# A change to a kernel

A Trainium2 kernel in raw Bass. Each change is traced through the code before it is run; then its result is given, and at the end why.

## The inputs

From the reference program:

~~~python
D_MODEL = 1024
BATCH = 1
SEQ = 256
DEPTH = 2
HEAD_DIM = 64
ROT_DIM = HEAD_DIM // 4
ROPE_THETA = 500000.0
NORM_EPS = 1e-6
MIX_WIDTH = D_MODEL
S5_WIDTH = MIX_WIDTH // 2
S5_GROUP = 16
S5_GROUPS = S5_WIDTH // S5_GROUP
S5_STATE = 64
MOBA_WIDTH = MIX_WIDTH - S5_WIDTH
MOBA_HEADS = MOBA_WIDTH // HEAD_DIM
MOBA_BLOCK = 256
MOBA_TOPK = 3
MOBA_QCHUNK = 32
EVEN_SPLITS = (S5_WIDTH, MOBA_WIDTH, MOBA_WIDTH, MOBA_WIDTH)
EVEN_PROJ = sum(EVEN_SPLITS)
RWKV_WIDTH = MIX_WIDTH // 2
RWKV_HEADS = RWKV_WIDTH // HEAD_DIM
RWKV_W_LORA = 64
RWKV_A_LORA = 64
RWKV_G_LORA = 128
RWKV_GN_EPS = 64e-5
RWKV_SPLITS = (RWKV_WIDTH, RWKV_WIDTH, RWKV_WIDTH, RWKV_W_LORA, RWKV_A_LORA, RWKV_G_LORA)
RWKV_PROJ = sum(RWKV_SPLITS)
DSA_WIDTH = MIX_WIDTH - RWKV_WIDTH
DSA_HEADS = DSA_WIDTH // HEAD_DIM
DSA_IDX_HEADS = 4
DSA_IDX_DIM = HEAD_DIM
DSA_TOPK = 256
DSA_QBLOCK = 128
DSA_SPLITS = (DSA_WIDTH, HEAD_DIM, HEAD_DIM, DSA_IDX_HEADS * DSA_IDX_DIM, DSA_IDX_DIM, DSA_IDX_HEADS)
~~~

The reference program's inputs, by name, type and shape:

~~~text
x: float32 [1, 256, 1024]
e_norm_mix: float32 [1, 1024]
e_w_in: float32 [1, 1024, 2048]
s5_a_re: float32 [1, 32, 64]
s5_a_im: float32 [1, 32, 64]
s5_log_dt: float32 [1, 32]
s5_b_re: float32 [1, 32, 64, 16]
s5_b_im: float32 [1, 32, 64, 16]
s5_c_re: float32 [1, 32, 16, 64]
s5_c_im: float32 [1, 32, 16, 64]
s5_d: float32 [1, 512]
s5_glu_w: float32 [1, 512, 512]
s5_glu_b: float32 [1, 512]
e_w_out: float32 [1, 1024, 1024]
e_norm_ffn: float32 [1, 1024]
ffn_w_gate: float32 [1, 1024, 2816]
ffn_w_up: float32 [1, 1024, 2816]
ffn_w_down: float32 [1, 2816, 1024]
o_norm_mix: float32 [1, 1024]
o_w_in: float32 [1, 1024, 2756]
rwkv_mu: float32 [1, 1792]
rwkv_w0: float32 [1, 512]
rwkv_w_up: float32 [1, 64, 512]
rwkv_a0: float32 [1, 512]
rwkv_a_up: float32 [1, 64, 512]
rwkv_g_up: float32 [1, 128, 512]
rwkv_k_k: float32 [1, 512]
rwkv_k_a: float32 [1, 512]
rwkv_r_k: float32 [1, 8, 64]
rwkv_ln_w: float32 [1, 512]
rwkv_ln_b: float32 [1, 512]
o_w_out: float32 [1, 1024, 1024]
o_norm_ffn: float32 [1, 1024]
moe_router: float32 [1, 1024, 8]
moe_w_gate: float32 [1, 8, 1024, 3584]
moe_w_up: float32 [1, 8, 1024, 3584]
moe_w_down: float32 [1, 8, 3584, 1024]
final_norm: float32 [1024]
~~~

## The kernel

This version passes the check below. Parts that the changes do not touch are left out, as marked.

~~~python
import math
from contextlib import ExitStack
import numpy as np
import concourse.bass as bass
from concourse import mybir
D, T, P = 1024, 256, 128
KD, NT = D // P, T // P
HD, HEADS = 64, 8
MW = HEADS * HD
KM = MW // P
G5, C5, N5 = 32, 16, 64
R5, LC = G5 // 2, 4
N4 = T // LC
FFN, FFE, NE = 2816, 3584, 8
FB = 512
# ... lines 16 to 24 left out
SLOTS = 7
# ... lines 26 to 115 left out
def trunk(nc, a, consts_dram, out):
    f32, i32 = mybir.dt.float32, mybir.dt.int32
    ALU, ACT, AX = mybir.AluOpType, mybir.ActivationFunctionType, mybir.AxisListType.X
    ADD, SUB, MUL = ALU.add, ALU.subtract, ALU.mult
    v, act_, pe_ = nc.vector, nc.scalar, nc.tensor
# ... lines 121 to 124 left out
    def sem(name):
        if name not in sems:
            sems[name] = ctx.enter_context(nc.semaphore(name))
        return sems[name]
    STEPS = {"s5_prep": ["s5_raw", "pcol_first", "s5_angle", "s5p_ready", "sq0_summed", "s5_turns", "s5_powers", "s5_b", "u_scaled", "s5_gt",
                         "frac_ready", "h_ready", "s5_states", "out_hi0", "out_hi1", "glu_raw"],
# ... lines 131 to 140 stand in the diff
    f32r = mybir.dt.float32r
    spans = [("ring", PAIR_SLOTS * KD * FB), ("ring2", (SLOTS - PAIR_SLOTS) * KD * FB), ("arena", ARENA), ("yT", KD * T)]
    with ExitStack() as views:
        ring_r, ring2_r, arena_r, yT_r = (views.enter_context(nc.sbuf_tensor(n + "_r", [P, w], f32r)) for n, w in spans)
    ring, ring2, arena, yT_flat = (sb(n, w) for n, w in spans)
# ... lines 146 to 149 left out
    xnT = sb("xnT", KD * T)[:, :].rearrange("p (k t) -> p k t", k=KD)
    yT = yT_flat[:, :].rearrange("p (k t) -> p k t", k=KD)
    pcol = sb("pcol", NVEC)
    bank = [ctx.enter_context(nc.psum_tensor(f"bank{i}", [P, 512], f32)) for i in range(8)]
    def C(name):
        o, n = coff[name]
        return con[:, o:o + n]
    def col(name, i):
        return pcol[:, VOFF[name] + i:VOFF[name] + i + 1]
    def carve(base, start, sizes):
        got, at = {}, start
        for name, n in sizes:
            got[name] = base[:, at:at + n]
            at += n
        return got, at
    def slot(s, w=KD * FB):
        buf, at = (ring, s) if s < PAIR_SLOTS else (ring2, s - PAIR_SLOTS)
        return buf[:, at * KD * FB:at * KD * FB + w]
# ... lines 168 to 215 left out
    NFFN = 7
    NODD, NOUT = ([n for n in range(NB0) if nblocks[n][0] == name][0] for name in ("o_w_in", "o_w_out"))
    NH0 = 2 * (NOUT - NFFN)
    slot_sem = [sem(f"slot{i}_loaded") for i in range(SLOTS)]
    slot_of = [n if n < NFFN else 3 + (n - NFFN) % 4 for n in range(NB0)]
    loads_of = [slot_of[:n + 1].count(slot_of[n]) for n in range(NB0)]
# ... lines 222 to 224 left out
    used_when += [(sem("lo_done" if n < NWHOLE else "pair_used"), 2 * (n - NFFN) + 2) for n in range(NFFN, NOUT)]
# ... lines 226 to 228 left out
    H_ODD = 2 * (NODD - NFFN)
# ... lines 230 to 232 left out
    def odd_ready(p):
# ... lines 234 to 236 left out
        return sem("pair_used"), H_ODD + 2 * q + 2
    def shift_place(i):
        return 0 if i == 6 else i + 1
    def pair(h, w=2048):
# ... lines 241 to 264 left out
    def flat(ap):
        return ap.rearrange("p a b -> p (a b)")
# ... lines 267 to 271 left out
    L1, end = carve(arena, 0, L1_LAYOUT)
# ... lines 273 to 275 left out
    sc, end = carve(ring, 0, [("Em", KM * T), ("KK", KM * T), ("A", KM * T), ("T", MW), ("Z", MW),
                              ("lw", KM * T), ("L", KM * T), ("tmp", KM * T), ("U", MW), ("S", MW // 2), ("Slam", MW // 2)])
    assert end <= 2 * KD * FB
    after_attention, end = carve(arena, 14 * T, [("TT", MW), ("Vt", MW), ("Kt", MW), ("Bt", MW), ("At", MW), ("GV", MW),
# ... lines 280 to 286 stand in the diff
    Vd = L1["Vd"].rearrange("p (t c) -> p t c", t=NT)
    wi = L1["wi"].rearrange("p (t c) -> p t c", t=NT)
    md = L1["md"].rearrange("p (t c) -> p t c", t=NT)
    relu = L1["relu"].rearrange("p (h c) -> p h c", h=4)
    st8 = L1["st8"].rearrange("p (a h) -> p a h", a=4)
    lw, Lc, Em, KK, Ag, tmp4, rk = (x.rearrange("p (k t) -> p k t", k=KM) for x in (
        sc["lw"], sc["L"], sc["Em"], sc["KK"], sc["A"], sc["tmp"], L1["rk"]))
# ... lines 294 to 307 stand in the diff
    bon = L1["bon"].rearrange("p (t h) -> p t h", t=NT)
    Sc, Slam = (sc[n].rearrange("p (f n) -> p f n", f=KM) for n in ("S", "Slam"))
    y_rest = ring2_r[:, 3 * KD * FB:3 * KD * FB + KM * T].rearrange("p (k t) -> p k t", k=KM)
    y_rounded = yT_r[:, 0:KM * T].rearrange("p (k t) -> p k t", k=KM)
    def odd_out_parts(b):
        o = (slot_of[NOUT + b] - PAIR_SLOTS) * KD * FB
        return pair(2)[b], ring2_r[:, o:o + 2048]
# ... lines 315 to 358 left out
    lg, e1, e2, t16, sel, gate, rank = (MO[n].rearrange("p (t e) -> p t e", t=NT) for n in (
# ... lines 360 to 367 left out
    for c_ in range(NWC):
# ... lines 369 to 375 left out
    def expert_place(it, j):
        s = EXPERT_SLOTS[j % SLOTS]
        return slot(s), slot_sem[s], 16 * (NEB // SLOTS) * it + 16 * (slot_of.count(s) + j // SLOTS + 1)
# ... lines 379 to 386 left out
    UNITS = KM * NT
# ... lines 388 to 393 left out
    def _(sp):
        s5_in = sem("s5_loaded")
        def s5_eigenvalues():
            for i, name in enumerate(["s5_a_re", "s5_a_im"]):
                sp.dma_start(small[i], a[name][0].rearrange("(r s) p -> r (s p)", s=2)).then_inc(sem("s5_a_loaded"), 16)
            sp.dma_start(small[2][:, 0:2], a["s5_log_dt"][0].rearrange("(r s) -> r s", s=2)).then_inc(
# ... lines 400 to 405 left out
        def s5_outputs():
            for m, name in enumerate(["s5_c_re", "s5_c_im"]):
                sp.dma_start(Craw[:, m], a[name][0].rearrange("(k g) c p -> (g c) k p", k=4)).then_inc(
# ... lines 409 to 412 left out
        sp.dma_start(con[:, 0:NHEAD], consts_dram[:, 0:NHEAD]).then_inc(sem("consts_loaded"), 16)
# ... lines 414 to 416 left out
        sp.dma_start(pre["vecs"][0:rows, :], a[gain][0].rearrange("(n p) -> n p", p=P)).then_inc(sem("s5_a_loaded"), 16)
        x_columns(1).then_inc(sem("x_in_Y_out"), 16)
        for n, (name, c, w) in enumerate(nblocks):
            if n == 0:
                sp.dma_start(view(0)[:, 0:4, :], src_of(name, c, w)[:, 0:4, :]).then_inc(sem("w0_first"), 16)
                sp.dma_start(view(0)[:, 4:KD, :], src_of(name, c, w)[:, 4:KD, :]).then_inc(slot_sem[0], 16)
                sp.dma_start(con[:, NHEAD:NFIRST], consts_dram[:, NHEAD:NFIRST]).then_inc(sem("more_consts_loaded"), 16)
                s5_inputs()
                continue
            if n == 2:
                s5_outputs()
                sp.dma_start(con[:, NFIRST:], consts_dram[:, NFIRST:]).then_inc(sem("all_consts_loaded"), 16)
            if n in (5, 6):
                sp.wait_ge(*step("s5_states"))
                sp.wait_ge(*step("K_done"))
            if loads_of[n] > 1:
                sp.wait_ge(*used_when[max(m for m in range(n) if slot_of[m] == slot_of[n])])
            sp.dma_start(view(n), src_of(name, c, w)).then_inc(slot_sem[slot_of[n]], 16)
        def load_block(e, j):
# ... lines 436 to 445 left out
            sp.dma_start(w.rearrange("p (k n) -> p k n", k=src.shape[1]), src).then_inc(loaded, 16)
        def load_expert(it, e):
            for j in range(NEB):
                sp.wait_ge(sem("block_used"), NEB * it + j - SLOTS + 1)
# ... lines 450 to 456 stand in the diff
        for j in (3, 4, 5, 6):
            sp.wait_ge(*used_when[NOUT + min(j - 3, 1)])
            load_block(0, j)
        for j in range(SLOTS, NEB):
            sp.wait_ge(sem("block_used"), j - SLOTS + 1)
# ... lines 462 to 464 left out
        sp.wait_ge(*step("work_ready"))
# ... lines 466 to 469 left out
        for t in range(NT):
            for i in range(2):
                half_d = slice(D // 2 * i, D // 2 * i + D // 2)
                sp.wait_ge(sem("y_final"), 2 * t + i + 1)
                sp.dma_start(out[0, t * P:t * P + P, half_d], htok[:, t, half_d]).then_inc(sem("out_stored"), 16)
        sp.wait_ge(sem("out_stored"), 16 * NT * 2)
    @block.gpsimd
    def _(pool):
        pl = nc.gpsimd
        chain = [0]
        def link(ins):
            chain[0] += 1
            ins.then_inc(sem("pool_chain"), 1)
            pool.wait_ge(sem("pool_chain"), chain[0])
        pl.memset(pre["Bz"], 0.0).then_inc(step("s5_zero")[0], 1)
        pool.wait_ge(*step("tilde_done"))
# ... lines 486 to 493 left out
        for t in range(NT):
            pool.wait_ge(sem("mk_raw"), t + 1)
            pool.wait_ge(sem("T_ready"), 2 * t + 2)
            mk = tile_of[t]["MK"].rearrange("p (h x) -> p h x", h=HEADS)
            pl.tensor_tensor(mk, mk, pair_mask[:, None, :].to_broadcast([P, HEADS, P]), MUL).then_inc(
                sem("mk_ready"), 1)
        pool.wait_ge(*step("sparse0_copied"))
        pl.tensor_tensor(hT[:, :, 0:P], hT[:, :, 0:P], sparse_out.rearrange("p (k n) -> p k n", k=KD), ADD).then_inc(
            step("sparse_added")[0], 1)
        pool.wait_ge(*step("bon_copied"))
# ... lines 504 to 509 stand in the diff
                                  bon[:, t, :, None].to_broadcast([P, HEADS, HD]), MUL))
            link(pl.tensor_tensor(own["P2"], own["P2"], L1["lnb"], ADD))
            pl.tensor_tensor(own["P2"], own["P2"], own["gs"], MUL).then_inc(step(f"p2_ready{t}")[0], 1)
# ... lines 513 to 537 left out
    def _(act):
# ... lines 539 to 548 left out
        def link(ins):
            chain[0] += 1
            ins.then_inc(sem("act_chain"), 1)
# ... lines 552 to 568 left out
        for i in range(4):
            act_.activation(flat(xnT[:, 2 * i:2 * i + 2, :]), flat(hT[:, 2 * i:2 * i + 2, :]), ACT.Square).then_inc(
# ... lines 571 to 674 left out
                act.wait_ge(sem("pair_used"), h - 2)
# ... lines 676 to 697 left out
        def split_xn(m, i):
            act.wait_ge(sem("xn_done"), 2 * m + i + 1)
            act.wait_ge(sem("pair_used"), FIRST_HALF[m] + i + 1)
            act_.activation(flat(XHI[m][:, 4 * i:4 * i + 4, :]), flat(xnT[:, 4 * i:4 * i + 4, :]), ACT.Copy).then_inc(
# ... lines 702 to 712 left out
        for h in range(3, 2 * len(ffn_steps) + 3):
            kind, c = ffn_steps[(h - 4) // 2] if h >= 4 and h % 2 == 0 else ("", 0)
            if kind == "gate":
                w = min(FB, FFN - c * FB) // P
                act.wait_ge(sem("pair_used"), h - 2)
# ... lines 718 to 726 left out
            if kind == "up":
                w = min(FB, FFN - c * FB) // P
                act.wait_ge(sem("hprod_done"), c + 1)
                if c >= 2:
                    act.wait_ge(sem("pair_used"), 2 * ffn_steps.index(("down", c - 2)) + 2)
# ... lines 732 to 759 left out
        def odd_attention(u):
            attention(u, UNITS, p0, L1["pT"], lambda w: yT[:, KM + w % KM, w // KM * P:w // KM * P + P])
# ... lines 762 to 764 left out
        act_.activation(shf[0:64, 12, :], shf[0:64, 12, :], ACT.Tanh).then_inc(sem("lora_in"), 1)
        act_.activation(shf[:, 13, :], shf[:, 13, :], ACT.Sigmoid).then_inc(sem("lora_in"), 1)
# ... lines 767 to 779 left out
        for dst, name in ((L1["lnw"], "rwkv_ln_w"), (L1["lnb"], "rwkv_ln_b")):
            act.dma_start(dst, a[name][0:1, :].to_broadcast([P, MW])).then_inc(sem("lora_loaded"), 16)
# ... lines 782 to 786 left out
        act.wait_ge(*step("kk_raw"))
        act_.activation(flat(tmp4), flat(KK), ACT.Square).then_inc(step("kk_sq")[0], 1)
        act.wait_ge(*step("kk_ss"))
        act_.activation(L1["st8"][:, 0:16], bank[3][:, 0:16], ACT.Sqrt).then_inc(step("kk_norm")[0], 1)
        act.wait_ge(*step("L_done"))
        act_.activation(flat(Em), flat(Lc), ACT.Exp, scale=-DECAY)
        act_.activation(flat(Lc), flat(Lc), ACT.Exp, scale=DECAY)
        act_.activation(flat(lw), flat(lw), ACT.Exp, scale=DECAY).then_inc(step("exps_done")[0], 1)
# ... lines 795 to 797 left out
        def kk_wide():
            act.wait_ge(*step("kk_inv"))
            act_.activation(sc["tmp"].rearrange("p (i d) -> p i d", d=HD),
                            L1["st8"][:, 0:16][:, :, None].to_broadcast([P, 16, HD]), ACT.Copy).then_inc(
                step("kk_wide")[0], 1)
        def sparse_copy():
            act.wait_ge(*step("sparse0_done"))
            act.wait_ge(sem("shifted"), 7)
# ... lines 806 to 828 stand in the diff
                last = act_.activation(MK[t][:, :, j, :, :], bank[4 + j][:, :].rearrange("p (f m n) -> p f m n", f=KM, m=2),
                                       ACT.Copy)
            last.then_inc(sem("mk_raw"), 1)
        def token_copy(t, i):
            act.wait_ge(sem("tok_T"), 4 * t + i + 1)
            act_.activation(tile_of[t][("Vt", "Kt", "Bt", "At")[i]], bank[6 + i % 2][:, :], ACT.Copy).then_inc(
                sem("tok_copied"), 1)
        def state_reader_copy(t):
            act.wait_ge(*step(f"WT{t}"))
            for ci in range(2):
                act_.activation(WT[t][:, ci], bank[ci][:, 0:T].rearrange("p (f n) -> p f n", f=KM), ACT.Copy).then_inc(
                    sem("WT_copied"), 1)
        def update_copy(c):
            t, R = c // 2, slice(CHUNK * (c % 2), CHUNK * (c % 2) + CHUNK)
            act.wait_ge(*((sem("U_done"), c) if c else (sem("U0_done"), 1)))
            act_.activation(sc["U"][R, 0:T], Ubank[t][0][R, :], ACT.Copy).then_inc(sem("U_copied"), 1)
        def group_std(t):
            act.wait_ge(sem("ya_done"), t + 1)
            act_.activation(sc["yb"], sc["ya"], ACT.Square).then_inc(sem("ya_squared"), 1)
            act.wait_ge(sem("gn_var"), t + 1)
# ... lines 849 to 854 stand in the diff
        token_copy(1, 0)
# ... lines 856 to 873 stand in the diff
        update_copy(3)
        group_std(0)
        yc_copy(0)
# ... lines 877 to 911 left out
        def y_main(n):
# ... lines 913 to 921 left out
            act_.activation(MO["Y"][0:CAP, FB:FB + FM], bank[5][0:CAP, 0:FM], ACT.Copy).then_inc(sem("Y_copied"), 1)
# ... lines 923 to 959 left out
        for t in range(NT):
            first, second, rest = (MO["m12"][:, o + t:o + t + 1] for o in (4, 8, 6))
# ... lines 962 to 967 left out
            act_.activation(MO["m12"][:, 10 + t:11 + t], second, ACT.Sqrt, scale=1.0 / D, bias=rest).then_inc(
                sem("final_rms"), 1)
    @block.vector
    def _(dve):
        chain = [0]
        def link(ins):
            chain[0] += 1
            ins.then_inc(sem("dve_chain"), 1)
# ... lines 976 to 989 left out
        def add_squares(n, i, sq=xnT):
            dve.wait_ge(sem("sq_done"), 4 * n + i + 1)
            ins = v.tensor_tensor(flat(sq[:, 0:2, :]), flat(sq[:, 0:2, :]), flat(sq[:, 2 * i:2 * i + 2, :]), ADD)
            if i == 3:
                ins.then_inc(step(f"sq{n}_summed")[0], 1)
# ... lines 995 to 1252 left out
                dve.wait_ge(sem("pair_used"), h - 2)
# ... lines 1254 to 1270 left out
                dve.wait_ge(sem("pair_used"), 2)
# ... lines 1272 to 1274 left out
        def first_odd_lo(x):
# ... lines 1276 to 1278 left out
            c_ = slice(x * 1024, x * 1024 + 1024)
# ... lines 1280 to 1309 left out
            link(v.tensor_tensor(L1["diff"].rearrange("p (k t) -> p k t", k=2), x[:, :, 0:T], x[:, :, 1:T + 1], SUB))
            for k in range(2):
                last = v.scalar_tensor_tensor(shf[:, 2 * i + k, :], L1["diff"][:, k * T:k * T + T],
                                              col("rwkv_mu", 2 * i + k), x[:, k, 1:T + 1], MUL, ADD)
            last.then_inc(sem("shifted"), 1)
        def odd_copy(p):
            dve.wait_ge(*odd_ready(p))
            b, i = bank[ODD_BANKS[p]], ODD_PAIRS[p]
            if i < 7:
                ins = by_rstd(raw[:, shift_place(i) % 2, :, 1:T + 1], b)
            elif i < 10:
                ins = by_rstd(draw[:, 2 * i - 14:2 * i - 12, :], b)
            else:
                v.tensor_tensor(draw[:, 6, :], b[:, 0:T], rstd[:, :], MUL)
                ins = v.tensor_tensor(draw[0:HD + 4, 7, :], b[0:HD + 4, T:2 * T], rstd[0:HD + 4, :], MUL)
# ... lines 1325 to 1347 left out
        def index_scores(t):
# ... lines 1349 to 1353 left out
            for h in range(1, 4):
                ins = v.scalar_tensor_tensor(acc, relu[:, h, 0:nk], wi[:, t, h:h + 1], acc, MUL, ADD)
                if h < 3:
                    link(ins)
                else:
                    ins.then_inc(sem("acc_done"), 1)
# ... lines 1360 to 1382 left out
        def rwkv_decay():
# ... lines 1384 to 1386 left out
            v.tensor_tensor(flat(lw), flat(Lc), flat(lw), SUB).then_inc(step("L_done")[0], 1)
        def rwkv_kk():
# ... lines 1389 to 1391 left out
            last.then_inc(step("kk_raw")[0], 1)
        def rwkv_kk_inverse():
            dve.wait_ge(*step("kk_norm"))
            kn = L1["st8"][:, 0:16]
            link(v.tensor_scalar(kn, kn, 1e-12, None, ALU.max))
            v.reciprocal(kn, kn).then_inc(step("kk_inv")[0], 1)
# ... lines 1398 to 1403 left out
        def rwkv_bonus():
# ... lines 1405 to 1408 left out
            dve.sem_inc(step("rk_done")[0], 1)
        def rwkv_scaled():
            dve.wait_ge(*step("exps_done"))
# ... lines 1412 to 1414 left out
        def rwkv_kk_unit(i):
            dve.wait_ge(*step("kk_back"))
# ... lines 1417 to 1421 left out
        def rwkv_tilde(i):
            f = slice(2 * i, 2 * i + 2)
            v.tensor_tensor(flat(Ag[:, f]), flat(Ag[:, f]), flat(Em[:, f]), MUL)
            v.scalar_tensor_tensor(AR[:, f, 0, :], KK[:, f, :], -1.0, lw[:, f, :], MUL, MUL).then_inc(
# ... lines 1426 to 1452 left out
        for u in range(UNITS + 1):
            if u < UNITS:
                scores(u, UNITS, p0, lambda u: md[:, u // KM, :])
            if u == 0:
                dve.wait_ge(sem("sc_read"), UNITS + 1)
            if u:
                normalise(u - 1, UNITS, p0)
            behind_scores(u)
        dve.wait_ge(*step("tilde_done"))
        pair_mask = con[:, coff["before"][0]:coff["before"][0] + P]
        def y_rests(t):
            if not t:
# ... lines 1465 to 1471 stand in the diff
            hi, lo = odd_out_parts(b)
            return v.tensor_tensor(lo[:, o], slot(s)[:, o], hi[:, o].bitcast(f32), SUB)
        def triangles(t, hh):
            own = tile_of[t]
            T4, TT4 = (own[n].rearrange("p (f j n) -> p f j n", f=KM, j=2) for n in ("T", "TT"))
            MB4 = own["MB"].rearrange("p (f j x) -> p f j x", f=KM, j=2)
# ... lines 1478 to 1487 left out
            last.then_inc(sem("A_copied"), 1)
            dve.wait_ge(sem("A_copied"), 2 * t + hh + 1)
# ... lines 1490 to 1492 left out
        def level_z(t, n):
            dve.wait_ge(sem(f"Z_done{t}"), n + 1)
            v.tensor_tensor(Zm[t], bank[2 * t][:, :].rearrange("p (h n) -> p h n", h=HEADS),
                            C(f"level{LEVELS[n + 1]}")[:, None, :].to_broadcast([P, HEADS, CHUNK]), MUL).then_inc(
                sem(f"Z_copied{t}"), 1)
        def level_t(t, n):
            own = tile_of[t]
            dve.wait_ge(sem(f"TZ_done{t}"), n + 1)
            if n < 4:
                v.tensor_tensor(own["T"], own["T"], bank[2 * t][:, :], ADD)
            v.tensor_tensor(own["TT"], own["TT"], bank[2 * t + 1][:, :], ADD).then_inc(sem(f"TT_ready{t}"), 1)
        def update_copy(c):
            t, R = c // 2, slice(CHUNK * (c % 2), CHUNK * (c % 2) + CHUNK)
            dve.wait_ge(*((sem("U_done"), c) if c else (sem("U0_done"), 1)))
            v.tensor_copy(sc["U"][R, T:2 * T], Ubank[t][1][R, :]).then_inc(sem("U1_copied"), 1)
        def next_state(c):
# ... lines 1509 to 1512 left out
            else:
                v.tensor_copy(Sc, ds).then_inc(sem("S_ready"), 1)
            if c < NCH - 2:
# ... lines 1516 to 1522 stand in the diff
                last = v.tensor_reduce(st_j[:, 0, j, :], Ybank[t][j].rearrange("p (f n) -> p f n", f=KM), AX, ADD)
            link(last)
            link(v.tensor_scalar(st8[:, 0, :], st8[:, 0, :], -1.0 / HD, None, MUL))
        def group_centre(t):
            for j in range(2):
                last = v.tensor_tensor(ya4[:, :, j, :], Ybank[t][j].rearrange("p (f n) -> p f n", f=KM),
                                       st_j[:, 0, j, :][:, :, None].to_broadcast([P, KM, HD]), ADD)
            last.then_inc(sem("ya_done"), 1)
# ... lines 1531 to 1550 stand in the diff
        level_t(0, 0)
        for n in range(1, 5):
            level_z(0, n)
            level_z(1, n - 1)
            level_t(0, n)
            level_t(1, n - 1)
# ... lines 1557 to 1584 stand in the diff
            if i == 3:
                ins.then_inc(step("hsq_summed")[0], 1)
            else:
                link(ins)
# ... lines 1589 to 1813 left out
    def _(pe):
# ... lines 1815 to 1817 left out
        ident = C("ident")
# ... lines 1819 to 1836 left out
        def keep_warm(b, n):
            for _ in range(n):
                pe_.matmul(b[:, 0:2 * P], ident, con[:, 0:2 * P], start=True, stop=True)
# ... lines 1840 to 2067 left out
        def gate_products():
            loaded(4)
            pe.wait_ge(sem("gelu_done"), 1)
            for m in range(KM):
                for k in range(KM):
                    last = pe_.matmul(half(bank[m // 2], m), view(4)[:, k, m * P:m * P + P], yT[:, k, :],
                                      start=(k == 0), stop=(k == KM - 1))
                if m % 2:
                    last.then_inc(sem("z_done"), 1)
# ... lines 2077 to 2104 left out
        def split_half(n, x, b, x_ready, first_bank_done=None, between=None):
# ... lines 2106 to 2111 left out
            for i in range(-(-cols // P)):
                c_ = slice(i * P, min(i * P + P, cols))
# ... lines 2114 to 2121 left out
            last.then_inc(sem("pair_used"), 1)
        def first_odd_half():
            xhi, xlo = XHI[2], XLOS[2]
            hi, lo = half_parts(NODD, 0)
            for kp in range(2):
# ... lines 2127 to 2131 left out
                for i in range(4):
                    c_ = slice(i * P, i * P + P)
# ... lines 2134 to 2138 left out
            last.then_inc(sem("pair_used"), 1)
        def ffn_down_last(c, n):
# ... lines 2141 to 2144 left out
            for i in range(KD):
                c_ = slice(i * P, i * P + P)
# ... lines 2147 to 2154 left out
            last.then_inc(sem("pair_used"), 2)
        def ffn_down(c, n):
# ... lines 2157 to 2160 left out
            for x in range(2):
                pe.wait_ge(sem("lo_done"), 2 * (n - NFFN) + x + 1)
                hi, lo = half_parts(n, x)
                for i in range(KD):
                    for j in range(w // 2):
                        c_, jj = slice(i * P, i * P + P), x * (w // 2) + j
# ... lines 2167 to 2169 left out
                last.then_inc(sem("pair_used"), 1)
# ... lines 2171 to 2188 left out
        pe.wait_ge(sem("pair_used"), 2 * len(ffn_steps))
        pe.sem_inc(sem("into_h"), 1)
        def whole_half(n, x, b, first_bank_done):
# ... lines 2192 to 2200 left out
            last.then_inc(sem("pair_used"), 1)
# ... lines 2202 to 2222 left out
        for t in range(NT):
            pe_.transpose(bank[2][:, T * t:T * t + P], draw[:, 4, t * P:t * P + P], ident)
            pe_.transpose(bank[2][:, T * t + P:T * t + P + HD + 4], draw[0:HD + 4, 7, t * P:t * P + P],
                          ident[0:HD + 4, 0:HD + 4]).then_inc(sem("kv_T"), 1)
# ... lines 2227 to 2251 left out
        def project_sparse(w):
# ... lines 2253 to 2258 left out
            pe.wait_ge(sem("o_copied"), UNITS + w + 1)
# ... lines 2260 to 2264 left out
            if w == KM - 1:
                last.then_inc(step("sparse0_done")[0], 1)
        def project_sparse_late(tiles):
            for i in tiles:
                for k in range(KM, KD):
                    pe_.matmul(half(bank[2 + i // 2], i)[:, P:2 * P], view(NOUT + i // 4)[:, k, (i % 4) * P:(i % 4) * P + P],
                               yT[:, k, P:2 * P], start=(k == KM and i % 2 == 0), stop=False, skip_group_check=True)
        ROWS = [slice(CHUNK * i, CHUNK * i + CHUNK) for i in range(2)]
        ACROSS = ROWS[::-1]
        def kk_squares():
            pe.wait_ge(sem("odd_copied"), 9)
            pe.wait_ge(*step("kk_sq"))
# ... lines 2277 to 2280 left out
            last.then_inc(step("kk_ss")[0], 1)
        def kk_turn_back():
            pe.wait_ge(*step("kk_wide"))
# ... lines 2284 to 2288 left out
            last.then_inc(step("kk_back")[0], 1)
# ... lines 2290 to 2307 left out
        def key_products(t):
            for f in range(KM):
                for j, ci, R, rows, cs_ in each_tile(t):
                    last = pe_.matmul(bank[4 + j][R, P * f:P * f + P], shf[rows, 4 + f, cs_], AR[rows, f, :, cs_],
                                      start=True, stop=True)
# ... lines 2313 to 2327 stand in the diff
        pe.wait_ge(sem("odd_rope"), 5)
        index_products(0)
        low_rank(0)
# ... lines 2331 to 2336 left out
        for u in range(UNITS + 2):
            attention(u, UNITS, lambda f, j: draw[HD * j:HD * j + HD, f, :],
                      lambda f, j: L1["kd"][HD * j:HD * j + HD, :],
                      lambda kt, h: Vd[:, kt, :], L1["pT"], dsa_first, between=lambda: in_between(u))
            if u == 0:
                pe.wait_ge(sem("odd_copied"), 7)
# ... lines 2343 to 2356 stand in the diff
        def jcol(f, j):
            return slice(T * j + f * HD, T * j + f * HD + HD)
        def turn_to_tokens(t, i):
            tc = slice(t * P, t * P + P)
            if i == 1:
                pe.wait_ge(sem("kb_scaled"), 4 * t + 4)
            if i >= 2:
# ... lines 2364 to 2370 stand in the diff
                if i < 3:
                    last = pe_.transpose(bank[6 + i % 2][:, k * P:k * P + P], src[:, k, tc], ident)
                else:
                    for ci in range(2):
                        cs_ = slice(t * P + CHUNK * ci, t * P + CHUNK * ci + CHUNK)
                        last = pe_.matmul(bank[7][ACROSS[ci], k * P:k * P + P], src[:, k, cs_], ident,
                                          start=True, stop=True)
            last.then_inc(sem("tok_T"), 1)
# ... lines 2379 to 2388 left out
        def level_t(t, n):
            pe.wait_ge(sem(f"Z_copied{t}"), n + 1)
            for h in range(HEADS):
                xc = slice(CHUNK * h, CHUNK * h + CHUNK)
                if n < 4:
                    for R, A in zip(ROWS, ACROSS):
                        pe_.matmul(bank[2 * t][R, xc], TT[t][A, h, :], Zm[t][A, h, :], start=True, stop=True)
# ... lines 2396 to 2409 stand in the diff
            pe.wait_ge(sem("tok_copied"), 7 + t)
            for f in range(KM):
                for j in range(2):
                    for R, A in zip(ROWS, ACROSS):
# ... lines 2414 to 2423 stand in the diff
                pe.wait_ge(sem("S_ready"), 2)
            for f in range(KM):
                for ci, A in enumerate(ACROSS):
                    for j in range(2):
                        last = pe_.matmul(bank[ci][ROWS[j], HD * f:HD * f + HD], tile_of[t]["At"][A, hcol(f, j)],
# ... lines 2429 to 2436 stand in the diff
                pe.wait_ge(sem("U1_copied"), 2)
            for f in range(KM):
                for j in range(2):
                    for R, A in zip(ROWS, ACROSS):
                        pe_.matmul(Ubank[t][j][R, HD * f:HD * f + HD], TT[t][A, 2 * f + j, :],
                                   tile_of[t]["GV"][A, jcol(f, j)],
# ... lines 2443 to 2445 left out
                                          tile_of[t]["Vt"][R, hcol(f, j)],
# ... lines 2447 to 2464 left out
                        pe_.matmul(bank[0][rows, HD * f:HD * f + HD], tile_of[t]["Kt"][R, hcol(f, j)],
                                   tile_of[t]["Vt"][R, hcol(f, j)], start=(f == 0), stop=False, skip_group_check=True)
# ... lines 2467 to 2480 left out
                        last = pe_.matmul(bank[0][rows, HD * f:HD * f + HD], tile_of[t]["Bt"][R, hcol(f, j)],
                                          sc["U"][R, jcol(f, j)], start=False, stop=(f == KM - 1),
                                          skip_group_check=True)
                last.then_inc(sem("dS_done"), 1)
        def chunk_outputs_of(c):
# ... lines 2486 to 2488 left out
            for f in range(KM):
                for j in range(2):
                    last = pe_.matmul(Ybank[t][j][R, HD * f:HD * f + HD], MB[t][R, f, j, 1, :], sc["U"][R, jcol(f, j)],
# ... lines 2492 to 2500 stand in the diff
        turn_to_tokens(0, 3)
        pe.wait_ge(sem("tok_copied"), 4)
        removal_products(1, 1)
        pe.wait_ge(sem("A_copied"), 3)
        key_products(1)
        level_t(0, 0)
        turn_to_tokens(1, 0)
        turn_to_tokens(1, 1)
        level_z(0, 1)
        level_z(1, 0)
        turn_to_tokens(1, 2)
        level_t(0, 1)
# ... lines 2513 to 2519 stand in the diff
        level_t(1, 1)
        level_z(0, 3)
# ... lines 2522 to 2531 stand in the diff
        state_readers(0)
        first_updates(0)
        chunk_keys(0)
# ... lines 2535 to 2551 left out
        chunk_reads(3)
        chunk_state(3)
        chunk_outputs_of(3)
        EARLY = 5
# ... lines 2556 to 2564 stand in the diff
            for t in range(NT):
                last = pe_.transpose(bank[2 * t + k // 4][:, (k % 4) * P:(k % 4) * P + P], xnT[:, k, t * P:t * P + P], ident)
                if k % 4 == 3:
                    last.then_inc(sem("xtok_T"), 1)
# ... lines 2569 to 2713 left out
~~~

## The check

Each version is built for the chip and then run in the instruction-level simulator with its race detector on. The run must end, and the outputs must be finite and agree with the reference within bounds. A version can fail by a data race, a semaphore race, a deadlock, NaN or inf, wrong values, a read of memory that it has not written, or a refusal by the build. The simulator fills memory that was never written with NaN and refuses most reads of bytes that still belong to an earlier tile.

## Change 1, to the kernel above

~~~diff
--- before.py
+++ after.py
@@ -131,10 +131,10 @@
              "s5_turned": ["s5_raw_T", "c_T", "K_done"],
              "s5_pool": ["s5_zero", "sparse_added", "p1_ready0", "p2_ready0", "p1_ready1", "p2_ready1"],
              "s5_act": ["xw_first", "xw_all", "s5_sin", "pcol_ready", "c_copied", "d0_ready", "b_spread", "table_ready", "kernel_ready", "glu_hi"],
-             "rwkv_prep": ["sq1_summed", "first_lo", "sq2_summed", "kk_raw", "L_done", "kk_inv", "rk_done", "tilde_half", "tilde_done", "y_rest0", "out_rest0", "y_rest1", "out_rest1"],
-             "rwkv_act": ["kk_sq", "kk_norm", "exps_done", "kk_wide", "sparse0_copied", "bon_copied", "out_rounded0", "out_rounded1"],
+             "rwkv_prep": ["sq1_summed", "first_lo", "sq2_summed", "kk_raw", "L_done", "kk_inv", "rk_done", "tilde_half", "tilde_done", "out_rest0", "out_rest1", "y_rest0", "y_rest1"],
+             "rwkv_act": ["kk_sq", "kk_norm", "exps_done", "kk_wide", "out_rounded0", "out_rounded1", "bon_copied", "sparse0_copied"],
              "routing": ["hsq_summed", "sel_ready", "m12_done", "count_read", "work_ready"],
-             "rwkv_turned": ["kk_ss", "kk_back", "sparse0_done", "bonus_done", "GV0", "GV1", "gate0", "gate1", "WT0", "WT1"]}
+             "rwkv_turned": ["kk_ss", "gate0", "gate1", "kk_back", "sparse0_done", "bonus_done", "GV0", "GV1", "WT0", "WT1"]}
     def step(name):
         of = [k for k in STEPS if name in STEPS[k]][0]
         return sem(of), STEPS[of].index(name) + 1
@@ -280,7 +280,7 @@
                                                  ("WT", MW), ("ya", MW), ("yb", MW), ("yq", MW)])
     assert end <= sum(w for _, w in L1_LAYOUT[:[n for n, _ in L1_LAYOUT].index("raw")])
     sc.update(after_attention)
-    sc.update({"gs": L1["diff"], "P2": L1["WA"], "AR": flat(xnT)})
+    sc.update({"AR": flat(xnT)})
     shf = L1["shift"].rearrange("p (k t) -> p k t", k=14)
     draw = L1["draw"].rearrange("p (k t) -> p k t", k=8)
     raw = L1["raw"].rearrange("p (b k t) -> p b k t", b=2, k=2)
@@ -294,14 +294,17 @@
     AR = sc["AR"].rearrange("p (k m t) -> p k m t", k=KM, m=2)
     lam = L1["lam"].rearrange("p (k c) -> p k c", k=KM)
     Kh, Bh = Em, KK
-    tile_of = [{n: sc[n] for n in ("T", "Z", "TT", "Vt", "Kt", "Bt", "At", "GV", "WT", "gs")}]
+    tile_of = [{n: sc[n] for n in ("T", "Z", "TT", "Vt", "Kt", "Bt", "At", "GV", "WT")}]
     tile_of[0].update({"MB": sc["lw"], "MK": sc["L"], "P1": sc["tmp"][:, 0:MW], "P2": L1["WA"]})
     second, end = carve(ring2, 3 * KD * FB + KM * T, [("MB", 2 * MW), ("MK", 2 * MW), ("T", MW), ("Z", MW)])
     assert end <= (SLOTS - PAIR_SLOTS) * KD * FB
     second["WT"] = second["T"]
     second.update({"TT": L1["TT1"], "Vt": sc["tmp"][:, MW:2 * MW], "At": sc["ya"], "GV": sc["yb"]})
-    second.update(carve(arena, 0, [("Kt", MW), ("Bt", MW), ("gs", MW), ("unused", MW), ("P1", MW), ("P2", MW)])[0])
+    second.update(carve(arena, 0, [("Kt", MW), ("Bt", MW), ("yq", MW), ("unused", MW), ("P1", MW), ("P2", MW)])[0])
     tile_of.append(second)
+    tile_of[0]["yq"] = sc["yq"]
+    for t_, own in enumerate(tile_of):
+        own["gs"] = ring2[:, 3 * KD * FB + MW * t_:3 * KD * FB + MW * t_ + MW]
     MB, MK = ([x[n].rearrange("p (f j m n) -> p f j m n", f=KM, j=2, m=2) for x in tile_of] for n in ("MB", "MK"))
     TT, Tm, Zm = ([x[n].rearrange("p (h n) -> p h n", h=HEADS) for x in tile_of] for n in ("TT", "T", "Z"))
     WT = [x["WT"].rearrange("p (i f n) -> p i f n", i=2, f=KM) for x in tile_of]
@@ -450,7 +453,7 @@
                 load_block(e, j)
         sp.wait_ge(*used_when[NOUT - 2])
         load_block(0, 0)
-        sp.wait_ge(sem("TZ_done0"), 5)
+        sp.wait_ge(sem("y_done"), NT)
         load_block(0, 1)
         sp.wait_ge(sem("bonus_used"), NT)
         load_block(0, 2)
@@ -504,6 +507,7 @@
         for t in range(NT):
             own = tile_of[t]
             pool.wait_ge(sem("gate_copied"), t + 1)
+            pool.wait_ge(sem("tok_copied"), 4 * t + 1)
             pl.tensor_tensor(own["P1"], L1["lnw"], own["gs"], MUL).then_inc(step(f"p1_ready{t}")[0], 1)
             P2 = own["P2"].rearrange("p (h n) -> p h n", h=HEADS)
             link(pl.tensor_tensor(P2, own["Vt"].rearrange("p (h n) -> p h n", h=HEADS),
@@ -806,23 +810,35 @@
             for b in range(2):
                 last = act_.activation(sparse_out[:, 512 * b:512 * b + 512], bank[b][:, :], ACT.Copy)
             last.then_inc(step("sparse0_copied")[0], 1)
-        for u in range(2, UNITS + 2):
+        def round_out(b, i):
+            if not i:
+                act.wait_ge(sem("pair_used"), H_ODD + 8)
+                act.wait_ge(slot_sem[slot_of[NOUT + b]], 16 * loads_of[NOUT + b])
+            o = slice(1024 * i, 1024 * i + 1024)
+            ins = act_.activation(odd_out_parts(b)[0][:, o], slot(slot_of[NOUT + b])[:, o], ACT.Copy)
+            if i:
+                ins.then_inc(step(f"out_rounded{b}")[0], 1)
+        def gate_copy(t):
+            act.wait_ge(*step(f"gate{t}"))
+            act_.activation(tile_of[t]["gs"], bank[2 + t][:, :], ACT.Copy).then_inc(sem("gate_copied"), 1)
+        def bonus_copy():
+            act.wait_ge(*step("bonus_done"))
+            act_.activation(L1["bon"], bank[4][:, 0:NT * HEADS], ACT.Copy).then_inc(step("bon_copied")[0], 1)
+        for u in range(2, UNITS + 1):
             odd_attention(u)
             if u == 2:
+                gate_copy(0)
+                gate_copy(1)
                 kk_wide()
+            if 3 <= u < UNITS - 1:
+                round_out((u - 3) // 2, (u - 3) % 2)
             if u == UNITS - 1:
+                bonus_copy()
                 sparse_copy()
         def yc_copy(t):
             act.wait_ge(sem("yc_T"), t + 1)
-            act_.activation(y_rounded[:, :, t * P:t * P + P], bank[1][:, :].rearrange("p (k n) -> p k n", k=KM),
+            act_.activation(y_rounded[:, :, t * P:t * P + P], bank[t][:, :].rearrange("p (k n) -> p k n", k=KM),
                             ACT.Copy).then_inc(sem("yc_copied"), 1)
-        def round_out(b):
-            act.wait_ge(sem("pair_used"), H_ODD + 8)
-            act.wait_ge(slot_sem[slot_of[NOUT + b]], 16 * loads_of[NOUT + b])
-            for i in range(2):
-                o = slice(1024 * i, 1024 * i + 1024)
-                last = act_.activation(odd_out_parts(b)[0][:, o], slot(slot_of[NOUT + b])[:, o], ACT.Copy)
-            last.then_inc(step(f"out_rounded{b}")[0], 1)
         def key_copy(t):
             act.wait_ge(sem("A_done"), 3 * t + 3)
             for j in range(2):
@@ -849,6 +865,7 @@
             act_.activation(st8[:, 2, :], st8[:, 1, :], ACT.Sqrt, scale=1.0 / HD, bias=C("gn_eps")).then_inc(
                 sem("gn_std"), 1)
         key_copy(0)
+        odd_attention(UNITS + 1)
         for i in range(4):
             token_copy(0, i)
         key_copy(1)
@@ -856,18 +873,11 @@
         token_copy(1, 1)
         token_copy(1, 2)
         token_copy(1, 3)
-        act.wait_ge(*step("bonus_done"))
-        act_.activation(L1["bon"], bank[4][:, 0:NT * HEADS], ACT.Copy).then_inc(step("bon_copied")[0], 1)
         for t in range(NT):
             act.wait_ge(*step(f"GV{t}"))
             act_.activation(tile_of[t]["GV"], bank[6 + t][:, :], ACT.Copy).then_inc(sem("GV_copied"), 1)
-        round_out(0)
-        for t in range(NT):
-            act.wait_ge(*step(f"gate{t}"))
-            act_.activation(tile_of[t]["gs"], bank[6 + t][:, :], ACT.Copy).then_inc(sem("gate_copied"), 1)
         state_reader_copy(0)
         update_copy(0)
-        round_out(1)
         update_copy(1)
         state_reader_copy(1)
         update_copy(2)
@@ -1465,7 +1475,7 @@
                 dve.wait_ge(*used_when[NOUT - 1])
             dve.wait_ge(sem("yc_copied"), t + 1)
             c_ = slice(t * P, t * P + P)
-            v.tensor_tensor(y_rest[:, :, c_], bank[1][:, :].rearrange("p (k n) -> p k n", k=KM),
+            v.tensor_tensor(y_rest[:, :, c_], bank[t][:, :].rearrange("p (k n) -> p k n", k=KM),
                             y_rounded[:, :, c_].bitcast(f32), SUB).then_inc(step(f"y_rest{t}")[0], 1)
         def out_rests(b, i):
             o, s = slice(1024 * i, 1024 * i + 1024), slot_of[NOUT + b]
@@ -1516,7 +1526,7 @@
                 dve.wait_ge(sem("S_ready"), c + 1)
                 link(v.tensor_tensor(Slam, Sc, lam[:, :, c + 1:c + 2].to_broadcast([P, KM, HD]), MUL))
         st_j = L1["st8"].rearrange("p (a f j) -> p a j f", a=4, j=2)
-        ya4, yq3 = sc["ya"].rearrange("p (f j n) -> p f j n", f=KM, j=2), sc["yq"].rearrange("p (h n) -> p h n", h=HEADS)
+        ya4 = sc["ya"].rearrange("p (f j n) -> p f j n", f=KM, j=2)
         def group_sums(t):
             dve.wait_ge(sem("y_done"), t + 1)
             for j in range(2):
@@ -1531,20 +1541,23 @@
             dve.wait_ge(sem("ya_done"), t + 1)
         def group_weighted(t):
             dve.wait_ge(*step(f"p1_ready{t}"))
-            if t:
-                dve.wait_ge(sem("yc_T"), t)
-            v.tensor_tensor(sc["yq"], sc["ya"], tile_of[t]["P1"], MUL)
+            v.tensor_tensor(tile_of[t]["yq"], sc["ya"], tile_of[t]["P1"], MUL)
             dve.wait_ge(sem("ya_squared"), t + 1)
             v.tensor_reduce(st8[:, 1, :], sc["yb"].rearrange("p (h n) -> p h n", h=HEADS), AX, ADD).then_inc(
                 sem("gn_var"), 1)
         def group_scaled(t):
+            yq = tile_of[t]["yq"]
+            yq3 = yq.rearrange("p (h n) -> p h n", h=HEADS)
             dve.wait_ge(sem("gn_std"), t + 1)
             link(v.reciprocal(st8[:, 3, :], st8[:, 2, :]))
             link(v.tensor_tensor(yq3, yq3, st8[:, 3, :][:, :, None].to_broadcast([P, HEADS, HD]), MUL))
             dve.wait_ge(*step(f"p2_ready{t}"))
-            v.tensor_tensor(sc["yq"], sc["yq"], tile_of[t]["P2"], ADD).then_inc(sem("bonus_used"), 1)
+            v.tensor_tensor(yq, yq, tile_of[t]["P2"], ADD).then_inc(sem("bonus_used"), 1)
         triangles(0, 0)
         triangles(0, 1)
+        dve.wait_ge(*step("out_rounded0"))
+        out_rests(0, 0)
+        out_rests(0, 1).then_inc(step("out_rest0")[0], 1)
         level_z(0, 0)
         triangles(1, 0)
         triangles(1, 1)
@@ -1557,28 +1570,25 @@
         update_copy(0)
         level_z(1, 4)
         next_state(0)
+        dve.wait_ge(*step("out_rounded1"))
+        out_rests(1, 0)
         level_t(1, 4)
         update_copy(1)
         next_state(1)
-        dve.wait_ge(*step("out_rounded0"))
-        out_rests(0, 0)
+        out_rests(1, 1).then_inc(step("out_rest1")[0], 1)
         update_copy(2)
         group_sums(0)
         next_state(2)
-        out_rests(0, 1).then_inc(step("out_rest0")[0], 1)
+        group_centre(0)
         update_copy(3)
-        group_centre(0)
         group_weighted(0)
-        group_scaled(0)
         group_sums(1)
         group_centre(1)
+        group_scaled(0)
         group_weighted(1)
+        group_scaled(1)
         y_rests(0)
-        group_scaled(1)
-        dve.wait_ge(*step("out_rounded1"))
-        out_rests(1, 0)
         y_rests(1)
-        out_rests(1, 1).then_inc(step("out_rest1")[0], 1)
         def add_hsq(i):
             dve.wait_ge(sem("sq_done"), 12 + i + 1)
             ins = v.tensor_tensor(flat(hsq[:, 0:2, :]), flat(hsq[:, 0:2, :]), flat(hsq[:, 2 * i:2 * i + 2, :]), ADD)
@@ -2313,15 +2323,30 @@
             last.then_inc(sem("A_done"), 1)
         def first_removal_products():
             pe.wait_ge(*step("sparse0_copied"))
+            pe.wait_ge(sem("gate_copied"), NT)
             pe.wait_ge(*step("tilde_half"))
             removal_products(0, 0)
             pe.wait_ge(*step("tilde_done"))
             removal_products(0, 1)
+        def gate_products():
+            pe.wait_ge(*step("kk_norm"))
+            for t in range(NT):
+                pe_.matmul(bank[2 + t][:, :], shf[:, 13, t * P:t * P + P], L1["GU"], start=True, stop=True).then_inc(
+                    step(f"gate{t}")[0], 1)
+        def bonus_products():
+            pe.wait_ge(*step("rk_done"))
+            for t in range(NT):
+                for k in range(KM):
+                    o = HEADS * t + 2 * k
+                    last = pe_.matmul(bank[4][:, o:o + 2], rk[:, k, t * P:t * P + P], C("pair"), start=True, stop=True)
+            last.then_inc(step("bonus_done")[0], 1)
         def in_between(u):
             if u == 1:
                 odd_half(5, 1)
             if u == 2:
-                keep_warm(bank[2], 3)
+                gate_products()
+            if u == UNITS - 1:
+                bonus_products()
             if u == UNITS:
                 first_removal_products()
             project_sparse(u - 3)
@@ -2343,14 +2368,16 @@
                 odd_half(5, 0)
                 kk_squares()
             if u == 3:
+                pe.wait_ge(sem("gate_copied"), 1)
                 kk_turn_back()
             if u == UNITS:
                 pe.wait_ge(sem("sc_read"), 2 * UNITS)
+                pe.wait_ge(*step("bon_copied"))
                 key_products(0)
         def yc_transpose(t):
             pe.wait_ge(sem("bonus_used"), t + 1)
             for k in range(KM):
-                last = pe_.transpose(bank[1][:, k * P:k * P + P], sc["yq"][:, k * P:k * P + P], ident)
+                last = pe_.transpose(bank[t][:, k * P:k * P + P], tile_of[t]["yq"][:, k * P:k * P + P], ident)
             last.then_inc(sem("yc_T"), 1)
         def hcol(f, j):
             return slice((2 * f + j) * HD, (2 * f + j) * HD + HD)
@@ -2364,7 +2391,7 @@
                 pe.wait_ge(sem("tok_copied"), 4 * t + i - 1)
             elif t:
                 pe.wait_ge(sem("A_copied"), 4)
-            else:
+            elif i:
                 pe.wait_ge(sem("o_copied"), 2 * UNITS)
             src = (shf[:, 8:12, :], Kh, Bh, AR[:, :, 0, :])[i]
             for k in range(KM):
@@ -2396,14 +2423,6 @@
                 for R in ROWS:
                     last = pe_.matmul(bank[2 * t + 1][R, xc], Zm[t][R, h, :], TT[t][R, h, :], start=True, stop=True)
             last.then_inc(sem(f"TZ_done{t}"), 1)
-        def bonus_products():
-            pe.wait_ge(sem("mk_raw"), 2)
-            pe.wait_ge(*step("rk_done"))
-            for t in range(NT):
-                for k in range(KM):
-                    o = HEADS * t + 2 * k
-                    last = pe_.matmul(bank[4][:, o:o + 2], rk[:, k, t * P:t * P + P], C("pair"), start=True, stop=True)
-            last.then_inc(step("bonus_done")[0], 1)
         def key_values(t):
             pe.wait_ge(sem("mk_ready"), t + 1)
             pe.wait_ge(sem("tok_copied"), 4 * t + 4)
@@ -2414,10 +2433,6 @@
                         last = pe_.matmul(bank[6 + t][A, jcol(f, j)], MK[t][R, f, j, 0, :], tile_of[t]["Vt"][R, hcol(f, j)],
                                           start=True, stop=True)
             last.then_inc(step(f"GV{t}")[0], 1)
-        def gate_product(t):
-            pe.wait_ge(sem("GV_copied"), t + 1)
-            pe_.matmul(bank[6 + t][:, :], shf[:, 13, t * P:t * P + P], L1["GU"], start=True, stop=True).then_inc(
-                step(f"gate{t}")[0], 1)
         def state_readers(t):
             pe.wait_ge(sem(f"TT_ready{t}"), 5)
             if t:
@@ -2429,8 +2444,8 @@
                                           TT[t][A, 2 * f + j, :], start=True, stop=True)
             last.then_inc(step(f"WT{t}")[0], 1)
         def first_updates(t):
-            pe.wait_ge(*step("bon_copied"))
-            pe.wait_ge(sem("gate_copied"), NT)
+            pe.wait_ge(sem("mk_raw"), 2)
+            pe.wait_ge(sem("GV_copied"), NT)
             pe.wait_ge(sem(f"TT_ready{t}"), 5)
             if t:
                 pe.wait_ge(sem("U_copied"), 2)
@@ -2492,9 +2507,9 @@
                                       start=False, stop=(f == KM - 1), skip_group_check=True)
             if c % 2:
                 last.then_inc(sem("y_done"), 1)
+        turn_to_tokens(0, 0)
         pe.wait_ge(sem("mk_raw"), 1)
         removal_products(1, 0)
-        turn_to_tokens(0, 0)
         turn_to_tokens(0, 1)
         level_z(0, 0)
         turn_to_tokens(0, 2)
@@ -2513,7 +2528,6 @@
         turn_to_tokens(1, 3)
         level_t(1, 0)
         level_z(0, 2)
-        bonus_products()
         level_z(1, 1)
         level_t(0, 2)
         key_values(0)
@@ -2522,10 +2536,8 @@
         key_values(1)
         level_z(1, 2)
         level_t(0, 3)
-        gate_product(0)
         level_t(1, 2)
         level_z(0, 4)
-        gate_product(1)
         level_z(1, 3)
         level_t(0, 4)
         level_t(1, 3)
@@ -2556,9 +2568,10 @@
         pe.wait_ge(sem("ya_done"), 1)
         project_sparse_late(range(EARLY))
         yc_transpose(0)
-        project_sparse_late(range(EARLY, KD))
-        pe.wait_ge(*step("y_rest0"))
+        project_sparse_late(range(EARLY, KD - 1))
         yc_transpose(NT - 1)
+        project_sparse_late([KD - 1])
+        keep_warm(bank[6], 1)
         pe.wait_ge(sem("yc_copied"), NT)
         pe.wait_ge(sem("o_copied"), 2 * UNITS)
         def turn_scaled(k):
~~~

### Trace

1. Hunks, in order.
 - STEPS: reorders names in `rwkv_prep`, `rwkv_act` and `rwkv_turned`.
 - Layout: `gs` moves to ring2 at `3*KD*FB + MW*t_`. Tile 1 gets its own `yq` at arena 1024..1536.
 - SP: `load_block(0, 1)` waits `y_done` 2.
 - Pool: adds a `tok_copied` `4*t+1` wait.
 - ACT: `gate_copy`, `bonus_copy` and the split `round_out` enter the attention loop. `odd_attention(9)` follows `key_copy(0)`. `yc_copy` uses `bank[t]`.
 - DVE: `out_rests` earlier, `group_centre(0)` earlier, `group_scaled` later, `y_rests` last, per-tile `yq`.
 - PE: gates into banks 2 and 3 at u=2, bonus into bank 4 at u=7, new waits, `turn_to_tokens(0, 0)` first, `yc_transpose` into `bank[t]`, `keep_warm(bank[6], 1)`.

2. Do the increments come in the order of the lists? UNITS = KM*NT = 8.
 - ACT: u=2 `kk_wide`; u=3 to 6 gives `round_out` (0,0), (0,1), (1,0), (1,1), so `out_rounded0` then `out_rounded1`; u=7 `bon_copied`, then `sparse0_copied`. This matches the list.
 - PE: `kk_squares()` sits under `if u == 0`. Then `gate0` and `gate1` in `in_between(2)`, `kk_back` after u=3, `sparse0_done` at w=3 (u=6), `bonus_done` at u=7, then GV and WT. This matches.
 - DVE: `tilde_done`, `out_rest0` after `triangles(0, 1)`, `out_rest1` after `next_state(1)`, `y_rest0`, `y_rest1`. This matches. Each semaphore keeps one incrementing engine.

3. Is the new `gs` memory free at u=2? FFN has 6 chunks, so 18 blocks; `o_w_in` has 1792 + 964 = 2756 columns, so 6 blocks. Then NOUT - 7 = 24 and block NOUT-1 is in slot 3 + 23%4 = 6. The `3*KD*FB` offset names slot 6 if PAIR_SLOTS is 3, which slots 3 to 6 and the offset suggest. The last reader of that block is `odd_half(5, 1)` at u=1. `gate_products` follows on PE, and `gate_copy` waits for it. The Trainium skill's TensorE page states that matmuls complete in program order, so the weights have been read.

4. `y_rest` starts at the same `3*KD*FB` and spans 1024 columns, exactly gs0 and gs1. Can `y_rests(0)` overwrite a live `gs`? It now runs after `group_scaled(1)`, whose `dve.wait_ge(*step(f"p2_ready{t}"))` at t=1 follows the Pool's last read of gs1. The `second` carve starts 1024 columns later. No overlap in time remains.

5. Gate banks. Bank 3 held `kk_ss`, read by ACT into `kk_norm`; `pe.wait_ge(*step("kk_norm"))` orders that. Bank 2 took `keep_warm` at the same point in the earlier code, and only PE touches it there. `kk_turn_back` reuses bank 2 after `gate_copied` 1. If it also writes bank 3, `kk_wide`, issued by ACT after `gate_copy(1)` on a strict FIFO queue, covers the second copy. `first_removal_products` waits `gate_copied` 2. Whether `GU` has landed rests on a wait in omitted lines.

6. Could u=2 deadlock? PE waits `kk_norm`, which ACT issues before its loop from `kk_ss` of u=0. ACT's `gate_copy` comes after `odd_attention(2)` and needs PE's `in_between(2)`. PE's `kk_turn_back` at u=3 needs `kk_wide`, which ACT issues after both copies. No cycle.

7. Bonus at u=7. PE waits only `rk_done`, then writes `bank[4][:, 0:16]`. Is bank 4 still holding scores that DVE reads? `key_products(0)`, which writes banks 4 and 5, waits `sc_read` 16. If units alternate between 4 and 5, unit 7 is in bank 5, and bank 4 holds unit 6. If each unit uses both, this write meets an unread score bank. The body of `attention` is left out, so the printed lines do not decide it. The later reuse is closed by `pe.wait_ge(*step("bon_copied"))` before `key_products(0)`.

8. ACT at u=7 waits `bonus_done` (PE u=7) and `sparse0_done` (PE u=6). PE at u=8 waits `sparse0_copied`. `key_copy(0)` needs key products after PE's u=8, and PE's u=9 needs nothing from after `key_copy(0)`. `odd_attention(9)` then copies the last output. It runs through.

9. `elif i:` drops the `o_copied` 16 wait for `turn_to_tokens(0, 0)` into bank 6; i=1 into bank 7 keeps it. This suits outputs in 7, with bank 6 free after the `sc_read` 16 wait. The bank assignment itself is omitted.

10. Pool and tile 1. P1 and P2 occupy arena 2048..3072, which is `shf` 8 to 11, the values. The old late gates ordered this; now `tok_copied` 5 shows that `turn_to_tokens(1, 0)` has read them. For t=0, `tok_copied` 1 gives Vt. The new `yq` at 1024..1536 is `shf` 4 and 5, last read by `key_products(1)`; Pool's `mk_raw` 2 precedes p1_ready1, which `group_weighted(1)` awaits.

11. `round_out` reads slots 3 and 4 after their load semaphores and writes `pair(2)`. ACT has already waited for `gate0`, so all odd halves are finished. `out_rests` writes columns 0..2047 of the slot, while sparse projection reads k from KM, columns 2048 up. These are disjoint, and each `out_rests` waits for its rounded copy.

12. `group_centre(0)` overwrites `sc["ya"]`, tile 1's `At`, now before `update_copy(3)`. Is `At` still being read? `update_copy(2)` waits `U_done` 2, which depends on WT1, after `state_readers(1)`. `yb`, tile 1's GV, is overwritten by ACT's square only after its `update_copy(3)`.

13. Statistics. `weighted(0)` waits `ya_squared` 1 before `group_centre(1)` rewrites `ya`. `scaled(0)` waits `gn_std` 1 before `weighted(1)` rewrites `st8[:, 1, :]`. Row 2 is rewritten only after `gn_var` 2, behind the reciprocal of tile 0. ACT's `yc_copy(0)` needs `bonus_used` 1, which needs only `gn_std` 1, so the pair does not lock.

14. `yc_transpose(0)` into bank 0: the last state read, `next_state(2)`, precedes `group_scaled(0)` on DVE. Bank 1 is separate, so dropping the `y_rest0` wait is harmless. `project_sparse_late` for i=5,6 comes after `bonus_used` 1, now behind `group_centre(1)`. `keep_warm(bank[6], 1)` follows `bonus_used` 2, when the U and Y readers are done.

15. `first_updates` loses `bon_copied` and `gate_copied`, whose copies moved earlier, and gains `mk_raw` 2 and `GV_copied` 2 for banks 4 to 7. `y_done` 2 for the SP load is later on PE than `TZ_done0` 5, and nothing before it needs that load.

16. Weighing: every printed count, order and lifetime closes. The riskiest new access is the bonus write to bank 4 at u=7, undecided by printed lines at its start and closed at its end by the `bon_copied` wait. For `gs`, the `p2_ready1` wait closes the overlap. The forecast is a pass, with a PSUM race as the main alternative.

Verdict before the run: it passes the check (chance of passing: 70 in 100).

### Result

The version passed the check. It also gave the right result on a Trainium2 chip.

## Why change 1 passed

A near version failed with a data race:

~~~text
RaceCondition: Single-core race (core 0)
WRITE(arena) without proper synchronization with prior op READ(arena) which is PE instruction #3017, but this WRITE is only synchronized with PE instructions through #2984.
Prior Instruction I-7138 :  PE Matmult wait:S[A_copied]>=4 out=[dt.float32@bank6_set:[[512, 128], [1, 128]]] in=[dt.float32@con_set:[[3718, 128], [1, 128]], dt.float32@arena_set+2176:[[14120, 128], [1, 128]]] start_tensor_calc=True stop_tensor_calc=True is_transpose=True tile_size=(128, 128) tile_position=(0, 0) 
[cut]
~~~

From that version to this one:

~~~diff
--- before.py
+++ after.py
@@ -508,4 +508,5 @@
             own = tile_of[t]
             pool.wait_ge(sem("gate_copied"), t + 1)
+            pool.wait_ge(sem("tok_copied"), 4 * t + 1)
             pl.tensor_tensor(own["P1"], L1["lnw"], own["gs"], MUL).then_inc(step(f"p1_ready{t}")[0], 1)
             P2 = own["P2"].rearrange("p (h n) -> p h n", h=HEADS)
~~~

Moving the gates early removed an ordering that tile 1's P1 relied on. In the `carve(arena, 0, ...)` list P1 starts at 4 × 512 = 2048 and P2 at 2560, so both cover `shf` 8 to 11. `turn_to_tokens(1, 0)` reads those on PE.

Before the change, Pool's `gate_copied` 2 came from an ACT copy placed after `token_copy(1, 3)`, so those reads were finished. Now `gate_copy(1)` runs at u=2. Pool's earlier `mk_raw` 2 reaches PE only as far as `key_products(1)`, which is issued before `turn_to_tokens(1, 0)`.

The added `pool.wait_ge(sem("tok_copied"), 4 * t + 1)` restores the order: at t=1 the value 5 needs `token_copy(1, 0)`, which waits for `tok_T` 5 after all four transposes.

The near version lacks just this line. Its message names a transpose with `wait:S[A_copied]>=4`, output in bank6, reading `arena_set+2176` = 8 × 256 + 128: k=0 of `turn_to_tokens(1, 0)`. PE was known only through #2984, not #3017. The writer is cut off, but column 2176 lies in tile 1's P1 (2048..2560), and the one added line stands directly before Pool's P1 multiply. The numbers agree: `level_t(0, 0)` issues 32 matmuls between `key_products(1)` and this transpose, so #2984 is the last key product and #3017 the first transpose.

The deciding rule, that a write to reused bytes needs a semaphore path from their last reader on another engine, comes from the message and agrees with the skill pages on independent engines.

The trace in hindsight. Step 10 decided it: it placed P1 and P2 at 2048..3072 over `shf` 8 to 11, saw that the late gates had ordered them, and named `tok_copied` 5. At t=0 the wait adds nothing, since `mk_raw` 2 already follows `token_copy(0, 3)` on ACT.

Step 13 is false in "which needs only `gn_std` 1": `bonus_used` 1 also needs `p2_ready0`, and in DVE order `y_done` 2. No cycle follows, because neither depends on `yc_copy(0)`.

Steps 5, 7, 9 and 12 lean on left-out lines (the GU load, score banks, the bank 6 and 7 roles, what `U_done` 2 implies). The simulator pass reports no race there, bonus write into bank 4 included; the right chip result agrees without proving each ordering.

To carry over. When a copy whose semaphore guarded a later write is moved earlier, list every buffer that the old wait also released, and check that another wait still covers the last reader of the bytes on another engine.
